# A change to a kernel

A Trainium2 kernel in raw Bass. Each change is traced through the code before it is run; then its result is given, and at the end why.

## The inputs

From the reference program:

~~~python
D_MODEL = 2048
BATCH = 1
SEQ = 256
DEPTH = 1
DEC_BATCH = 8
DEC_SEQ = 4
PAST_LEN = 1024
PAGE_SIZE = 128
HEAD_DIM = 64
D_MIX = D_MODEL
D_ATT = D_MIX // 4
D_SSD = D_MIX // 2
D_LRU = D_MIX - D_ATT - D_SSD
H_ATT = D_ATT // HEAD_DIM
H_SSD = D_SSD // HEAD_DIM
SSD_GROUPS = 2
SSD_STATE = 128
SSD_CHUNK = 128
CONV_W = 4
SSD_CONV_DIM = D_SSD + 2 * SSD_GROUPS * SSD_STATE
LRU_BLOCKS = D_LRU // HEAD_DIM
LRU_BW = D_LRU // LRU_BLOCKS
LRU_C = 8.0
D_FF = ((8 * D_MODEL // 3 + 127) // 128) * 128
Q_BLOCK = 128
RMS_EPS = 1e-6
IN_SIZES = (D_ATT, D_ATT, D_ATT, H_ATT, D_SSD, SSD_CONV_DIM, H_SSD, D_LRU, D_LRU)
N_IN = sum(IN_SIZES)
kernel_name = "hymba_fox_ssd_rglru_macaron_step"
F32 = jnp.float32
~~~

The reference program's inputs, by name, type and shape:

~~~text
x_prompt: float32 [1, 256, 2048]
x_sample: float32 [8, 4, 2048]
cache_k: float32 [1, 80, 128, 8, 64]
cache_v: float32 [1, 80, 128, 8, 64]
cache_logf: float32 [1, 80, 128, 8]
page_table: int32 [8, 8]
state_ssd: float32 [1, 8, 16, 64, 128]
state_ssd_conv: float32 [1, 8, 3, 1536]
state_lru: float32 [1, 8, 512]
state_lru_conv: float32 [1, 8, 3, 512]
ffn1_norm: float32 [1, 2048]
ffn1_w_gate: float32 [1, 2048, 5504]
ffn1_w_up: float32 [1, 2048, 5504]
ffn1_w_down: float32 [1, 5504, 2048]
mix_norm: float32 [1, 2048]
w_in: float32 [1, 2048, 5144]
fox_b_f: float32 [1, 8]
ssd_conv_w: float32 [1, 4, 1536]
ssd_conv_b: float32 [1, 1536]
ssd_dt_bias: float32 [1, 16]
ssd_a_log: float32 [1, 16]
ssd_d: float32 [1, 16]
ssd_norm: float32 [1, 1024]
lru_conv_w: float32 [1, 4, 512]
lru_conv_b: float32 [1, 512]
lru_w_a: float32 [1, 8, 64, 64]
lru_b_a: float32 [1, 512]
lru_w_x: float32 [1, 8, 64, 64]
lru_b_x: float32 [1, 512]
lru_lambda: float32 [1, 512]
w_out: float32 [1, 2048, 2048]
ffn2_norm: float32 [1, 2048]
ffn2_w_gate: float32 [1, 2048, 5504]
ffn2_w_up: float32 [1, 2048, 5504]
ffn2_w_down: float32 [1, 5504, 2048]
final_norm: float32 [2048]
~~~

## The kernel

This version passes the check below. Parts that the changes do not touch are left out, as marked.

~~~python
from contextlib import ExitStack
import numpy as np
import concourse.bass as bass
from concourse import mybir
F32 = mybir.dt.float32
F32R = mybir.dt.float32r
I32 = mybir.dt.int32
ACT = mybir.ActivationFunctionType
ALU = mybir.AluOpType
AX = mybir.AxisListType
P = 128
D = 2048
KT = D // P
NP_, ND, NT = 256, 8, 4
NS = ND * NT
N = NP_ + NS
DFF = 5504
FT = DFF // P
GROUPS = (15, 15, 13)
HG = max(GROUPS)
EPS = 1e-6
H_ATT, H_SSD, HD, ST = 8, 16, 64, 128
PAGE, PAGES = 128, 8
PAST = PAGE * PAGES
POOLP = 80
VRING = 4
SEGW = 3 * P + NS
CW = 4
HC = CW - 1
XBC, DSSD, DLRU = 1536, 1024, 512
XT_, LT_ = XBC // P, DLRU // P
LRU_C = 8.0
O_Q, O_K, O_V, O_F, O_Z = 0, 512, 1024, 1536, 1544
O_XBC, O_DT, O_G, O_U = 2568, 4104, 4120, 4632
BIG = 1.0e30
MIX = 1
IN_TILES, OUT_TILES = 41, 32
LOADS = 4
R_CW, R_CB, R_LW, R_LB, R_BA, R_BX, R_LAM, R_NRM = 0, 48, 60, 76, 80, 84, 88, 92
NPAR = 100
AT = {}
class Plan:
    def __init__(self, nc, at, end):
        self.nc, self.at, self.end = nc, at, end
    def __call__(self, name, shape, dtype=F32):
        size = 4 * int(np.prod(shape[1:]))
        t = self.nc.alloc_sbuf_tensor_at(name, list(shape), dtype, offset=self.at)
        AT[name] = self.at
        self.at += -(-size // 32) * 32
        assert self.at <= self.end, (name, self.at, self.end)
        return t
def build(nc, I, O):
    ctx = ExitStack()
    sems = {}
    def sem(name):
        if name not in sems:
            sems[name] = ctx.enter_context(nc.semaphore(name))
        return sems[name]
    SB0, SB1 = 4224, 229344
    fixed = Plan(nc, SB0, SB1)
    wraw = fixed("wraw", [P, LOADS, KT * P])
    whi = fixed("whi", [P, 2, KT * P], F32R)
    wlo = fixed("wlo", [P, 2, KT * P], F32R)
    xn_hi = fixed("xn_hi", [P, KT, N], F32R)
    xn_lo = fixed("xn_lo", [P, KT, N], F32R)
    ident = fixed("ident", [P, P])
# ... lines 67 to 72 left out
    bmask = fixed("bmask", [P, ND])
# ... lines 74 to 77 left out
    XAT = fixed.at
    xT = fixed("xT", [P, KT, N])
    ARENA = fixed.at
# ... lines 81 to 133 left out
    LATE = mix.at
# ... lines 135 to 154 left out
    xsn = ep("xsn", [P, 3, DSSD])
    bnat = ep("bnat", [P, 3, 256])
    cbm = ep("cbm", [P, 2, SEGW])
    zT = ep("zT", [P, 8, N])
    lst = ep("lst", [P, 4, 9])
    lseg = ep("lseg", [P, 2, SEGW])
    mseg = ep("mseg", [P, 2, SEGW])
    snew = ep("snew", [P, 2, 512])
    hout = Plan(nc, AT["vpage"], ARENA)("hout", [P, 2, 512])
    bexp = Plan(nc, AT["xn_hi"] + 4 * 4 * N, AT["xn_lo"])("bexp", [P, 2, ND, P], F32R)
    def over(other, name, shape, dtype=F32):
        return Plan(nc, AT[other], SB1)(name, shape, dtype)
    h0 = Plan(nc, AT["xn_lo"] + 4 * 4 * N, AT["ident"])("h0", [P, 4, 512])
    grs = over("lwa", "grs", [P, 3, 2, N])
    m_hi = Plan(nc, AT["lseg"], A1)("m_hi", [P, 8, N], F32R)
    m_lo = Plan(nc, AT["attT"], AT["gT"])("m_lo", [P, 8, N], F32R)
    h0t = over("gT", "h0t", [P, 2, 512])
    sst = over("gT", "sst", [P, 2, 512])
    ys = over("uT", "ys", [P, 1024])
    xw = over("uT", "xw", [P, DSSD], F32R)
    bsp = over("ctmp", "bsp", [P, 256], F32R)
    lrs = over("lwa", "lrs", [P, 512])
# ... lines 177 to 180 left out
    bank = [ctx.enter_context(nc.psum_tensor(f"bank{i}", [P, 512], F32)) for i in range(8)]
    STAT = 7
# ... lines 183 to 194 left out
    NORM = {"ffn1": (0, 0, 0), "mix": (1, XO0, 1), "ffn2": (1 + MIX, XA0[1, 0], 2), "final": (2 + MIX, XA0[1, 2] + KT, 3)}
    FN = [NORM["ffn1"][0], NORM["ffn2"][0]]
    def cols(w, k0, nk, c0, width=P):
        rows = w.rearrange("(k p) c -> p k c", p=P)
        return rows[:, k0:k0 + nk, bass.ds(c0, width)]
    def tile_ap(buf, slot, nk):
        return buf[:, slot, 0:nk * P]
    WG = [I["ffn1_w_gate"][0], I["ffn2_w_gate"][0]]
    WU = [I["ffn1_w_up"][0], I["ffn2_w_up"][0]]
    WD = [I["ffn1_w_down"][0], I["ffn2_w_down"][0]]
    IN0, OUT0 = seg["in"], seg["out"]
    T_Q, T_K, T_V, T_X, T_U, T_G, T_Z = 1, 5, 9, 13, 25, 29, 33
    IN_COL = [O_F] + [o + P * j for o, c in ((O_Q, 4), (O_K, 4), (O_V, 4), (O_XBC, 12), (O_U, 4), (O_G, 4), (O_Z, 8))
                      for j in range(c)]
    x_save = nc.dram_tensor("x_save", [P, KT, N], F32, kind="Internal").ap()
    suf_d = nc.dram_tensor("suf_d", [ND, H_ATT, PAST], F32, kind="Internal").ap()
    SC, CS, WDC = 0, 1, 2
    SR = slice(32, 48)
    SQ = [slice(NS * r, NS * (r + 1)) for r in range(4)]
    def sampled(ap):
        return ap.rearrange("p (b t) -> p b t", t=NT)
    def strided(ap, at, *dims):
        return bass.AP(ap.tensor, ap.offset + at, [list(ap.ap[0])] + [list(d) for d in dims])
    def windows(ap, at):
        return strided(ap, at, (HC + NT, ND), (1, NT))
    STEPS = [("in", 0), ("in", 1), ("in", 2), ("gates", 0), ("in", 3), ("gates", 1), ("in", 4), ("gates", 2), ("in", 5)]
# ... lines 221 to 223 left out
    def tile():
        return [("in", next(tiles))]
# ... lines 226 to 230 left out
    STEPS += [("merge_heads", 0), ("keys_end", 1)] + tile() + [("max", 1)] + tile() + [("probs", 1)]
    for what, pages in (("lru_gates", (8, 9)), ("lru_decay", (10,)), ("lru_scan", (11, 12)), ("lru_out", (13,))):
        STEPS += [(what,)] + [("values", n) for n in pages] + tile()
    STEPS += [("values", 14), ("values", 15), ("scale", 1)] + tile() + [("merge_heads", 1)]
    heads = iter(range(H_SSD + 2))
    def ssd(n):
        return [("ssd", next(heads)) for _ in range(n)]
    STEPS += [("turn_x", b) for b in range(3)] + [("scores",), ("hist", 0), ("hist", 1)] + tile()
    STEPS += [("hist", 2), ("hist", 3)] + ssd(2) + tile()
    STEPS += ssd(2) + [("in", IN_TILES), ("merge", 0)]
    outs = iter(range(KT))
    units = iter(range(2 * ND + 1))
    def out(n=1):
        return [("out", next(outs)) for _ in range(n)]
    STEPS += [("decay_s",)]
    for n, h in enumerate(heads):
        j, odd = h // 2 - 2, h % 2
        STEPS += [("ssd", h), ("unit", next(units)), ("sum_prompt" if odd else "gate_prompt", j)]
        STEPS += out() if n % 3 != 2 else []
    for u, more in zip(units, ([("gate_prompt", 7)], [("sum_prompt", 7)] + out(), [])):
        STEPS += [("unit", u)] + more
    STEPS += [("carry",)] + out() + [("groups", 0), ("decay_x",)] + out() + [("groups", 1)] + out() + [("groups", 2)] + out()
    STEPS += [("state", 0), ("state", 1), ("groups", 3)] + out()
    JOB = {}
    for step in STEPS:
        what, i = step[0], step[-1]
        names = {"suffix": [("later",)], "turn_gates": [("nat",), ("dec",)],
                 "turn_kv": [(x, b) for b in range(3) for x in "kv"],
                 "keys": [("kt", u) for u in range(4 * i, 4 * i + 4)] if what == "keys" else [],
                 "probs": [("pt", i, q) for q in range(3)], "merge_heads": [("heads", i)],
                 "lru_gates": [(x, c) for c in range(4) for x in ("r", "i")],
                 "hist": [("hist", i)], "lru_out": [("lru_state",)],
# ... lines 263 to 273 left out
    def page_of(u):
        return (u // 32 * 4 + u % 4) * PAGES + u % 32 // 4
    def key_slot(r):
        return kts[:, r, :] if r < 2 else kvn[:, r - 2, 0:512]
    def value_slot(u):
        w = u - 32
        if w < 0:
            return u % VRING, u // VRING + 1
        slot = w % (2 * VRING)
        return slot, w // (2 * VRING) + 1 + (32 // VRING if slot < VRING else 0)
    def in_bank(t):
        return bank[t % 2 if t else 4]
    def side(*name):
        return bank[5 + JOB[name] % 3]
    def claim(pe, *name):
        j = JOB[name]
        if j >= 3:
            pe.wait_ge(sem(f"side_read{j % 3}"), j // 3)
        return side(*name)
    def side_done(*name):
        return sem(f"side_done{JOB[name] % 3}")
    def side_read(*name):
        return sem(f"side_read{JOB[name] % 3}")
    def take(eng, *name):
        eng.wait_ge(side_done(*name), JOB[name] // 3 + 1)
        return side(*name)
    def copied(eng, *name):
        eng.wait_ge(side_read(*name), JOB[name] // 3 + 1)
    def h0_of(name, u):
        t = I[name] if name in I else O[name]
        return t[0, 4 * (u % 2):4 * (u % 2) + 4, u // 2 * 2:u // 2 * 2 + 2].rearrange("b e p n -> (e p) b n")
    def copies(ap, n):
        return ap.unsqueeze(1).to_broadcast([ap.shape[0], n, ap.shape[1]])
    def seg_slot(h):
        return mseg[:, h % 3, :] if h % 3 < 2 else mseg3[:]
    def spread(ap, n):
        return ap.unsqueeze(2).to_broadcast([ap.shape[0], ap.shape[1], n])
    def back(ap):
        step, n = ap.ap[-1]
        return bass.AP(ap.tensor, ap.offset + step * (n - 1), [list(d) for d in ap.ap[:-1]] + [[-step, n]])
    def rows_of(blk):
        return P if blk < 2 else NS
    def toks(blk):
        return slice(blk * P, blk * P + rows_of(blk))
    PAIRS = ((slice(0, NP_), 0, slice(0, NP_)), (slice(NP_, 3 * P), 1, slice(P, NP_)),
# ... lines 319 to 321 left out
    def _(sp):
        for r in range(2):
            sp.dma_start(xnat[:, r, :], I["x_prompt"][0, r * P:(r + 1) * P, :]).then_inc(sem(f"x_loaded{r}"), 16)
        sp.dma_start(xnat[0:NS, 2, :], I["x_sample"].rearrange("b t d -> (b t) d")).then_inc(sem("x_loaded2"), 16)
        def load(base, it4, j, src, nk):
            i = base + j + it4
            if not isinstance(i, int) or i >= LOADS:
                sp.wait_ge(sem("lo_done"), i - LOADS + 1)
            elif i == 1:
                sp.wait_ge(sem("x_loaded1"), 16)
            elif i:
                sp.wait_ge(sem(f"raw_ready{i - 1}"), 16)
            slot = (base + j) % LOADS
            sp.dma_start(tile_ap(wraw, slot, nk).rearrange("p (k c) -> p k c", k=nk), src)\
                .then_inc(sem(f"raw_ready{slot}"), 16)
        for f in range(2):
            for g, n in enumerate(GROUPS):
# ... lines 339 to 353 left out
            if f == 0 and MIX:
                sp.wait_ge(sem("lo_done"), IN0 - LOADS + 1)
                win = I["w_in"][0]
                slot = IN0 % LOADS
                to = tile_ap(wraw, slot, KT).rearrange("p (k c) -> p k c", k=KT)
                sp.dma_start(to[:, :, 0:H_ATT], cols(win, 0, KT, O_F, H_ATT)).then_inc(sem("w_small"), 16)
                sp.dma_start(to[:, :, 64:72], cols(win, 0, KT, O_F, H_ATT)).then_inc(sem("w_small"), 16)
                sp.dma_start(to[:, :, 32:48], cols(win, 0, KT, O_DT, H_SSD)).then_inc(sem(f"raw_ready{slot}"), 16)
                wo = I["w_out"][0].rearrange("(a k p) c -> p a k c", a=4, p=P)
                def load_out(part, it4, j):
                    slot = (OUT0 + j) % LOADS
                    sp.wait_ge(sem("lo_done"), it4 + (OUT0 + part * KT + j - LOADS + 1))
                    for a, q in enumerate(((0, 3), (1, 2))[part]):
                        sp.dma_start(wraw[:, slot, a * 512:(a + 1) * 512].rearrange("p (k c) -> p k c", k=4),
                                     wo[:, q, :, bass.ds(it4 * P + j * P, P)])\
                            .then_inc(sem(f"wo_half{slot}" if a else f"raw_ready{slot}"), 16)
                def load_mix(n):
                    if n < IN_TILES:
                        load(IN0, 0, n, cols(win, 0, KT, IN_COL[n], P), KT)
                    else:
                        n -= IN_TILES
                        load_out(n // KT, 0, n % KT)
                def load_page(buf, slot, name, u):
                    at = page_of(u)
                    page = sp.value_load(pid[0:1, at:at + 1], min_val=0, max_val=POOLP - 1)
                    sp.dma_start(buf[:, slot, :],
                                 I[name][0].rearrange("n s h d -> (n s) (h d)")[bass.ds(page * PAGE, PAGE), :])\
                        .then_inc(sem(f"{name}_loaded{slot}"), 16)
                def value_page_free(u):
                    w = u - 32
                    if 4 <= w < 8:
                        sp.wait_ge(sem("scores_read"), 2)
                    elif w >= 8:
                        sp.wait_ge(sem("vpage_used"), u - 2 * VRING + 1)
                    elif u >= VRING:
                        sp.wait_ge(sem("vpage_used"), u - VRING + 1)
                def load_h0(u):
                    sp.dma_start(h0[:, u % 4, :].rearrange("q (j n) -> q j n", j=4), h0_of("state_ssd", u))\
                        .then_inc(sem(f"h0_loaded{u % 4}"), 16)
                AHEAD = LOADS - 1
# ... lines 394 to 396 left out
                for step in STEPS:
# ... lines 398 to 418 left out
                        sp.dma_start(O[po][0, 0, :, c], hout[0:HC, i % 2, :]).then_inc(sem(f"hist_stored{i % 2}"), 16)
                        sp.dma_start(O[so][0].rearrange("b w c -> (b w) c")[:, c], hout[HC:HC + HC * ND, i % 2, :])\
                            .then_inc(sem(f"hist_stored{i % 2}"), 16)
                        if i == 3:
                            for q in range(2):
                                sp.wait_ge(sem(f"hist_stored{q}"), 64)
                            sp.wait_ge(sem("lru_done"), 1)
                            sp.dma_start(xT[:], x_save).then_inc(sem("x_back"), 16)
                    elif what == "merge":
                        sp.wait_ge(sem("merged"), 8)
                        for u in range(4):
                            load_h0(u)
                    elif what == "unit" and i:
                        u = i - 1
                        copied(sp, "up", u)
                        sp.dma_start(h0_of("ssd_state_sample", u), snew[:, u % 2, :].rearrange("q (j n) -> q j n", j=4))\
                            .then_inc(sem(f"snew_stored{u % 2}"), 16)
                        if u + 4 < 2 * ND:
                            load_h0(u + 4)
# ... lines 438 to 454 left out
    def _(pool):
        pool.memset(ident[:], 0.0).then_inc(sem("ident_zero"), 1)
        pool.memset(ones[:], 1.0).then_inc(sem("const_ready"), 1)
        pool.wait_ge(sem("ident_zero"), 1)
# ... lines 459 to 504 left out
        def sum_square(n, k):
            pool.wait_ge(sem("squared"), n * KT + k + 1)
            if isinstance(k, int) and k == 0:
                if n:
                    pool.wait_ge(sem("stat_ready"), n)
                pool.tensor_copy(ssum[:], sq[:, 0, :]).then_inc(sem("summed"), 1)
            else:
                raise AssertionError
        def sum_rest(n, k, odd):
            pool.wait_ge(sem("squared"), n * KT + k + 1)
            pool.wait_ge(sem("summed"), n * KT + k)
            pool.tensor_tensor(ssum[:], ssum[:], sq[:, odd, :], ALU.add).then_inc(sem("summed"), 1)
        def sums(n):
            sum_square(n, 0)
            sum_rest(n, 1, 1)
            with pool.Fori(1, KT // 2) as it:
                sum_rest(n, it * 2, 0)
                sum_rest(n, it * 2 + 1, 1)
# ... lines 523 to 557 left out
        KO, VO = [O["k_prompt"][0, 0], O["k_sample"][0]], [O["v_prompt"][0, 0], O["v_sample"][0]]
# ... lines 559 to 611 left out
    def _(pe):
# ... lines 613 to 628 left out
        pe.wait_ge(sem("x_kept2"), 1)
        pe.transpose(bank[2][0:P, 0:64], gnat[:], ident[0:64, 0:64]).then_inc(sem("gains_turned"), 1)
        def turn_histories():
            pe.wait_ge(sem("params_loaded"), 8 * 16)
# ... lines 633 to 639 left out
                pe.transpose(bank[4][:, 384 + c * ND:384 + (c + 1) * ND], h0n[:, c * P:(c + 1) * P], ident[0:ND, 0:ND])
            pe.wait_ge(sem("tables_ready"), 1)
            pe.wait_ge(sem("fold_ready"), 1)
            for r in range(4):
                m = pe.matmul(bank[4][32 * r:32 * r + 32, 416:420], tris[0:NS, :], fold[:], start=True, stop=True)
            m.then_inc(sem("hist_turned"), 1)
        def stat(n):
            pe.wait_ge(sem("summed"), (n + 1) * KT)
            pe.matmul(bank[STAT][:, 0:N], ones[:], ssum[:], start=True, stop=True).then_inc(sem("stat_ready"), 1)
        def products(out, slot, k, nk, rhs_hi, rhs_lo):
            hi = whi[:, slot, k * P:(k + 1) * P]
            lo = wlo[:, slot, k * P:(k + 1) * P]
            pe.matmul(out, hi, rhs_hi, start=k == 0, stop=False)
            pe.matmul(out, lo, rhs_hi, start=False, stop=False)
            return pe.matmul(out, hi, rhs_lo, start=False, stop=k == nk - 1)
        def up_pair(f, base, it4, m, first_norm):
            for j in range(2):
                i = base + it4 + 2 * m + j
                pe.wait_ge(sem("lo_done"), i + 1)
                for k in range(KT):
                    if first_norm and j == 0:
                        pe.wait_ge(sem("xn_ready"), FN[f] * KT + k + 1)
                    last = products(bank[(base + 2 * m + j) % 4][:, 0:N], (base + j) % 2, k, KT,
                                    xn_hi[:, k, :], xn_lo[:, k, :])
                last.then_inc(sem("w_used"), 1)
                if first_norm and j == 1 - f:
                    stat(FN[f])
        def mix_tensor():
            def one_row(rows, r, n=P):
                return ident[rows, r:r + 1].to_broadcast([rows.stop - rows.start, n])
            def turn(out, src, n=P):
                return pe.transpose(out, src, ident[0:n, 0:n])
            def turn_copies(out, src, many, n=P):
                if many == 1:
                    return turn(out, src, n)
                for r in range(many):
                    m = pe.matmul(out[r * NS:(r + 1) * NS, :], src, ident[0:n, 0:n], start=True, stop=True)
                return m
            def in_tile(t):
                i = IN0 + t
                pe.wait_ge(sem("lo_done"), i + 1)
                if t >= 3:
                    pe.wait_ge(sem("in_taken"), t - 1)
                for k in range(KT):
                    if t == 0:
                        pe.wait_ge(sem("xn_ready"), KT + k + 1)
                    last = products(in_bank(t)[:, 0:N], i % 2, k, KT, xn_hi[:, k, :], xn_lo[:, k, :])
                last.then_inc(sem("w_used"), 1)
                if t == 0:
                    stat(1)
            def prompt_pv(h):
                to = claim(pe, "pv", h)[(h % 2) * HD:(h % 2 + 1) * HD, :]
                at = (h % 2) * 384
                v = slice(512 + h * HD, 512 + (h + 1) * HD)
                copied(pe, "p", h)
                pe.matmul(to[:, 0:P], kvn[:, 0, v], pts[:, at:at + P], start=True, stop=True)
                pe.matmul(to[:, P:NP_], kvn[:, 0, v], pts[:, at + P:at + NP_], start=True, stop=False)
                m = pe.matmul(to[:, P:NP_], kvn[:, 1, v], pts[:, at + NP_:at + 384], start=False, stop=True)
                m.then_inc(side_done("pv", h), 1)
# ... lines 699 to 713 left out
            def ssd_y(j):
# ... lines 715 to 721 left out
                    pe.matmul(to[:, P:NP_], xsn[:, 0, c], m[:, P:NP_], start=True, stop=False)
                for to, c, m in halves:
                    pe.matmul(to[:, P:NP_], xsn[:, 1, c], m[:, NP_:3 * P], start=False, stop=True)
                for to, c, m in halves:
                    last = pe.matmul(to[:, NP_:N], xsn[0:NS, 2, c], m[0:NS, 3 * P:SEGW], start=True, stop=True)
                last.then_inc(side_done("y", j), 1)
            def out_tile(part, n, it4, first):
                i = OUT0 + part * KT + n + it4
                pe.wait_ge(sem("lo_done"), i + 1)
                if not (first and part == 0 and n < 2):
                    pe.wait_ge(sem("x_added"), XO0 + part * KT + n + it4 - 1)
                for k in range(8):
                    if first and part == 0 and n == 0 and k in (0, 4):
                        pe.wait_ge(sem("merged"), k + 4)
                    if part == 0:
                        rhs = [x[:, k + 8 * (k >= 4), :] for x in (xn_hi, xn_lo)]
                    else:
                        rhs = [x[:, k, :] for x in (m_hi, m_lo)]
                    last = products(bank[n % 2][:, 0:N], (OUT0 + n) % 2, k, 8, *rhs)
                last.then_inc(sem("w_used"), 1)
            for step in STEPS:
                what, i = step[0], step[-1]
# ... lines 744 to 765 left out
                elif what == "turn_kv":
                    for b in range(3):
                        for x, src in (("k", kT), ("v", attT)):
                            to = claim(pe, x, b)
                            pe.wait_ge(sem("in_taken"), T_V if x == "k" else T_X)
                            for j in range(4):
                                m = turn(to[0:rows_of(b), j * P:(j + 1) * P], src[:, j, toks(b)])
# ... lines 773 to 870 left out
                elif what == "turn_x":
                    pe.wait_ge(sem("conv_silu"), 3)
                    for half in range(2):
                        to = claim(pe, "x", i, half)
                        for c in range(4):
                            src = xsT[:, 4 * half + c, toks(i)]
                            m = turn_copies(to[:, c * P:(c + 1) * P], src, 1 if i < 2 else 4)
                        m.then_inc(side_done("x", i, half), 1)
                    to = claim(pe, "b", i)
                    for c in range(2):
# ... lines 881 to 900 left out
                elif what == "state":
                    to = claim(pe, "state", i)
                    pe.wait_ge(sem("xw_ready"), 1)
                    for j in range(4):
                        c = 4 * i + j
                        for b in range(2):
                            m = pe.matmul(to[:, j * P:(j + 1) * P], xsn[:, b, c * P:(c + 1) * P], bnat[:, b, i * ST:(i + 1) * ST],
                                          start=b == 0, stop=b == 1)
                    m.then_inc(side_done("state", i), 1)
                elif what == "unit":
                    if i < 2 * ND:
                        to = claim(pe, "ht", i)
                        pe.wait_ge(sem(f"h0_loaded{i % 4}"), 16 * (i // 4 + 1))
                        for j in range(4):
                            m = turn(to[:, j * P:(j + 1) * P], h0[:, i % 4, j * P:(j + 1) * P])
                        m.then_inc(side_done("ht", i), 1)
                    if i:
                        u = i - 1
                        c, b0 = u // 2, 4 * (u % 2)
                        to = claim(pe, "up", u)
                        pe.wait_ge(sem("bexp_ready"), 2)
                        pe.matmul(to[:, :], xw[:, c * P:(c + 1) * P], bexp[:, c // 4, b0:b0 + 4, :],
                                  start=True, stop=True).then_inc(side_done("up", u), 1)
                        copied(pe, "ht", u)
                        for q in range(4):
                            m = pe.matmul(bank[2 + c // 4][NS * q:NS * (q + 1), c % 4 * P:(c % 4 + 1) * P],
                                          cpad[:, c // 4, b0 + q, :], h0t[:, u % 2, q * P:(q + 1) * P],
                                          start=b0 == 0, stop=b0 > 0)
                        m.then_inc(sem("h0t_used"), 1)
                elif what == "carry":
                    to = claim(pe, "ys")
# ... lines 932 to 940 left out
                elif step == ("groups", 0):
                    to = claim(pe, "mean")
                    pe.wait_ge(sem("gsq_ready"), 1)
                    pe.matmul(to[:, 0:2 * NS], ones[:], gsq[:].rearrange("p g t -> p (g t)"), start=True, stop=True)\
                        .then_inc(side_done("mean"), 1)
            pe.wait_ge(sem("merged"), 16)
            for j in range(4):
                out_tile(1, j, 0, True)
# ... lines 949 to 951 left out
        for f in range(2):
            if f:
                mix_tensor()
            for g, n in enumerate(GROUPS):
# ... lines 956 to 970 left out
                base = seg["down", f, g]
                def down(it4, j, first):
                    i = base + it4 + j
                    pe.wait_ge(sem("lo_done"), i + 1)
                    if first:
                        pe.wait_ge(sem("gated"), ff0 + n - 1 + (j >= 2))
# ... lines 977 to 983 left out
                    last.then_inc(sem("w_used"), 1)
# ... lines 985 to 1006 left out
    def _(act):
# ... lines 1008 to 1022 left out
        def square(n, k, odd, wait_pool):
            if wait_pool:
                act.wait_ge(sem("summed"), n * KT + k - 1)
            act.activation(sq[:, odd, :], xT[:, bass.ds(k, 1), :].rearrange("p o t -> p (o t)"), ACT.Square)\
                .then_inc(sem("squared"), 1)
        def hi(base, it4, j, nk):
            i = base + it4 + j
            slot = (base + j) % LOADS
            act.wait_ge(sem(f"raw_ready{slot}"), 16 * ((base + j) // LOADS + 1) + it4 * 4)
            if not isinstance(i, int) or i >= 2:
                act.wait_ge(sem("w_used"), i - 1)
            act.copy(tile_ap(whi, (base + j) % 2, nk), tile_ap(wraw, slot, nk)).then_inc(sem("hi_done"), 1)
# ... lines 1035 to 1043 left out
        def silu(ff, par):
            act.wait_ge(sem("scaled"), ff + 1)
            act.activation(sg[:, par, :], sg[:, par, :], ACT.Silu).then_inc(sem("silu_done"), 1)
        def root(n):
            act.wait_ge(sem("mean_ready"), n + 1)
            act.activation(rs[:, 1, :], rs[:, 0, :], ACT.Ln).then_inc(sem("root_step"), 1)
            act.wait_ge(sem("root_step"), 2 * n + 1)
            act.activation(rs[:, 1, :], rs[:, 1, :], ACT.Exp, scale=-0.5).then_inc(sem("root_step"), 1)
        def round_x(n, k):
            act.activation(xn_hi[:, bass.ds(k, 1), :].rearrange("p o t -> p (o t)"),
                           xT[:, bass.ds(k, 1), :].rearrange("p o t -> p (o t)"), ACT.Copy,
                           scale=gains[:, n, bass.ds(k, 1)]).then_inc(sem("xhi_ready"), 1)
        X_DONE = [0, XO0, XO0 + OUT_TILES, XA0[1, 2] + KT]
        def finish_x(n, k, odd, wait_pool):
            if wait_pool:
                act.wait_ge(sem("summed"), n * KT + k - 1)
            act.wait_ge(sem("x_added"), k + (X_DONE[n] - KT + 1))
            if n < 3:
                round_x(n, k)
            square(n, k, odd, False)
        def mix_scalar():
            def hi_mix(n):
                if n < IN_TILES:
                    hi(IN0, 0, n, KT)
                else:
                    n -= IN_TILES
                    act.wait_ge(sem(f"wo_half{(OUT0 + n) % LOADS}"), 16 * (n // 4 + 1))
                    hi(OUT0, 0, n, 8)
# ... lines 1072 to 1074 left out
            for step in STEPS:
# ... lines 1076 to 1083 left out
                        act.wait_ge(sem("in_taken"), T_Z + 4 * q + 4)
# ... lines 1085 to 1167 left out
                        act.wait_ge(sem(f"hist_stored{i % 2}"), 32)
                    act.copy(hout[0:HC + HC * ND, i % 2, :], src[0:HC + HC * ND, :]).then_inc(side_read("hist", i), 1)
                elif what == "lru_scan":
                    act.wait_ge(sem("lru_square"), 4)
                    act.activation(uT[:], uT[:], ACT.Sqrt).then_inc(sem("lru_root"), 1)
                elif what == "lru_out":
                    act.wait_ge(sem("in_taken"), T_Z)
                    act.activation(gT[:], gT[:], ACT.Gelu_apprx_tanh).then_inc(sem("g_ready"), 1)
                elif what == "merge":
                    act.wait_ge(sem("w_used"), IN0 + IN_TILES)
                    copied(act, "heads", 1)
                    act.copy(xn_hi[:, 0:4, :], attT[:]).then_inc(sem("m_rounded"), 1)
                    act.wait_ge(sem("lru_done"), 1)
                    act.copy(xn_hi[:, 12:16, :], gT[:]).then_inc(sem("m_rounded"), 1)
                elif what == "ssd":
                    if i < H_SSD:
                        copied(act, "acs", i)
                        w, s = lseg[:, i % 2, 0:3 * P], lseg[0:NS, i % 2, 3 * P:]
                        act.activation(w, w, ACT.Exp)
# ... lines 1187 to 1189 left out
                elif what == "state":
                    src = take(act, "state", i)
                    act.wait_ge(sem("h0t_used"), 2 * ND)
                    act.copy(sst[:, i, :], src[:, :]).then_inc(side_read("state", i), 1)
                elif what == "unit" and i < 2 * ND:
                    src = take(act, "ht", i)
# ... lines 1196 to 1199 left out
                    act.wait_ge(sem("gated_y"), i + 1)
                    act.activation(zT[:, i, 0:NP_], xsT[:, i, 0:NP_], ACT.Square).then_inc(sem("y_squared"), 1)
                elif what == "carry":
                    act.wait_ge(sem("gated_y"), 9)
# ... lines 1204 to 1219 left out
            with act.Fori(1, KT // 4) as it:
                for j in range(4):
                    act.wait_ge(sem(f"wo_half{(OUT0 + j) % LOADS}"), it * 16 + 16 * 5)
                    hi(OUT0 + KT, it * 4, j, 8)
                    finish_x(2, it * 4 + (j - 2), j % 2, True)
# ... lines 1225 to 1285 left out
    def _(dve):
# ... lines 1287 to 1309 left out
        def scale_y(k, added):
            dve.wait_ge(sem("x_added"), added)
            dve.tensor_scalar(yT[:, bass.ds(k, 1), :].rearrange("p o t -> p (o t)"),
                              xT[:, bass.ds(k, 1), :].rearrange("p o t -> p (o t)"), gains[:, 3, bass.ds(k, 1)], None,
                              ALU.mult).then_inc(sem("y_gained"), 1)
        def split_x(n, k):
            dve.wait_ge(sem("xhi_ready"), n * KT + k + 1)
            dve.scalar_tensor_tensor(out=xn_lo[:, bass.ds(k, 1), :].rearrange("p o t -> p (o t)"),
                                     in0=xT[:, bass.ds(k, 1), :].rearrange("p o t -> p (o t)"),
                                     scalar=gains[:, n, bass.ds(k, 1)],
                                     in1=xn_hi[:, bass.ds(k, 1), :].rearrange("p o t -> p (o t)").bitcast(F32),
                                     op0=ALU.mult, op1=ALU.subtract).then_inc(sem("xn_ready"), 1)
        def lo(base, it4, j, nk):
            i = base + it4 + j
            dve.wait_ge(sem("hi_done"), i + 1)
            s = (base + j) % 2
            dve.tensor_tensor(tile_ap(wlo, s, nk), tile_ap(wraw, (base + j) % LOADS, nk),
                              tile_ap(whi, s, nk).bitcast(F32), ALU.subtract).then_inc(sem("lo_done"), 1)
        def pre(i, bk, ff, par):
            dve.wait_ge(sem("w_used"), i + 1)
            if not isinstance(ff, int) or ff >= 2:
                dve.wait_ge(sem("gated"), ff - 1)
            dve.tensor_tensor(sg[:, par, :], bank[bk][:, 0:N], rs[:, 2, :], ALU.mult).then_inc(sem("scaled"), 1)
        def gate(i, bk, ff, par, slot):
            dve.wait_ge(sem("w_used"), i + 1)
# ... lines 1335 to 1347 left out
        def add_x(i, bk, n_add, before, k, scale):
            dve.wait_ge(sem("w_used"), i + 1)
            if before is not None:
                dve.wait_ge(sem("x_added"), before)
            xk = xT[:, bass.ds(k, 1), :].rearrange("p o t -> p (o t)")
            dve.scalar_tensor_tensor(out=xk, in0=bank[bk][:, 0:N], scalar=scale, in1=xk, op0=ALU.mult,
                                     op1=ALU.add).then_inc(sem("x_added"), 1)
        class Chain:
            n = 0
            def __call__(self, instruction):
                instruction.then_inc(sem("chain"), 1)
                self.n += 1
                dve.wait_ge(sem("chain"), self.n)
        chain = Chain()
        def absolute(e, v):
            dve.scalar_tensor_tensor(out=e, in0=v, scalar=-1.0, in1=v, op0=ALU.mult, op1=ALU.max)\
                .then_inc(sem("abs_ready"), 1)
        def softplus(v, e, s, p, q, nth):
            softplus_start(e, s, p, q, nth)
            softplus_end(v, s, p, q)
        def softplus_start(e, s, p, q, nth):
            dve.wait_ge(sem("exp_ready"), nth)
            chain(dve.tensor_scalar(s, e, 2.0, None, ALU.add))
            chain(dve.reciprocal(s, s))
            chain(dve.tensor_tensor(s, s, e, ALU.mult))
            chain(dve.tensor_tensor(p, s, s, ALU.mult))
            chain(dve.tensor_scalar(q, p, 1.0 / 17, None, ALU.mult))
        def softplus_end(v, s, p, q):
            for c in range(15, 1, -2):
                chain(dve.scalar_tensor_tensor(out=q, in0=q, scalar=1.0 / c, in1=p, op0=ALU.add, op1=ALU.mult))
            chain(dve.scalar_tensor_tensor(out=q, in0=q, scalar=1.0, in1=s, op0=ALU.add, op1=ALU.mult))
            chain(dve.tensor_scalar(v, v, 0.0, None, ALU.max))
            chain(dve.scalar_tensor_tensor(out=v, in0=q, scalar=2.0, in1=v, op0=ALU.mult, op1=ALU.add))
# ... lines 1381 to 1388 left out
        def keep_histories():
            dve.wait_ge(sem("hist_turned"), 1)
            dve.tensor_copy(params[:], bank[6][:, 0:NPAR])
            dve.tensor_copy(histT[:].rearrange("p c h -> p (c h)"), bank[4][:, 0:384])
            dve.tensor_copy(h0T[:].rearrange("p c b -> p (c b)"), bank[4][:, 384:416])
            dve.tensor_copy(masks[:].rearrange("p g (b t) -> p (g b) t", t=NT),
                            bank[4][:, 416:420].unsqueeze(1).to_broadcast([P, 2 * ND, NT])).then_inc(sem("masks_step"), 1)
        def out_add(n, part):
            dve.wait_ge(sem("w_used"), OUT0 + part * KT + n + 1)
            if part:
                dve.wait_ge(sem("x_added"), XO0 + n + 1)
            elif n == 0:
                dve.wait_ge(sem("x_back"), 16)
            dve.tensor_tensor(xT[:, n, :], xT[:, n, :], bank[n % 2][:, 0:N], ALU.add).then_inc(sem("x_added"), 1)
        def mix_vector():
            rms = rs[:, 2, :]
            def take_in(t):
                dve.wait_ge(sem("w_used"), IN0 + t + 1)
# ... lines 1407 to 1413 left out
                        .then_inc(sem("in_taken"), 1)
                elif t < T_K:
                    dve.scalar_tensor_tensor(out=qT[:, t - T_Q, :], in0=acc, scalar=HD ** -0.5, in1=rms, op0=ALU.mult,
                                             op1=ALU.mult).then_inc(sem("in_taken"), 1)
                elif t < T_X:
                    to = kT[:, t - T_K, :] if t < T_V else attT[:, t - T_V, :]
                    dve.tensor_tensor(to, acc, rms, ALU.mult).then_inc(sem("in_taken"), 1)
# ... lines 1421 to 1425 left out
                    dve.tensor_tensor(to, acc, rms, ALU.mult).then_inc(sem("in_taken"), 1)
# ... lines 1427 to 1434 left out
                dve.tensor_tensor(windows(r, 2 * HC + NP_), sampled(acc[:, NP_:N]), sampled(rms[:, NP_:N]), ALU.mult).then_inc(sem("in_taken"), 1)
                dve.wait_ge(sem("in_taken"), t + 1)
# ... lines 1437 to 1456 left out
                def by_head(ap):
                    return ap.rearrange("p (h c) -> p h c", c=HD)
# ... lines 1459 to 1474 left out
            def lo_mix(n):
                if n < IN_TILES:
                    lo(IN0, 0, n, KT)
                else:
                    lo(OUT0, 0, n - IN_TILES, 8)
# ... lines 1480 to 1483 left out
            for step in STEPS:
# ... lines 1485 to 1512 left out
                    dve.wait_ge(sem("in_taken"), 1)
# ... lines 1514 to 1643 left out
                elif what == "turn_x":
                    n = P
                    for half in range(2):
                        src = take(dve, "x", i, half)
                        dve.tensor_tensor(xsn[0:n, i, half * 512:(half + 1) * 512].rearrange("p (h c) -> p h c", c=HD),
                                          src[0:n, :].rearrange("p (h c) -> p h c", c=HD),
                                          spread(nat[0:n, i, 32 + 8 * half:40 + 8 * half], HD), ALU.mult)\
                            .then_inc(side_read("x", i, half), 1)
                    src = take(dve, "b", i)
                    dve.tensor_copy(bnat[0:n, i, :], src[0:n, 0:256]).then_inc(side_read("b", i), 1)
# ... lines 1654 to 1663 left out
                elif what == "merge":
                    dve.wait_ge(sem("m_rounded"), 1)
                    dve.tensor_tensor(xn_lo[:, 0:4, :], attT[:], xn_hi[:, 0:4, :].bitcast(F32), ALU.subtract)\
                        .then_inc(sem("merged"), 4)
                    dve.wait_ge(sem("m_rounded"), 2)
                    dve.tensor_tensor(xn_lo[:, 12:16, :], gT[:], xn_hi[:, 12:16, :].bitcast(F32), ALU.subtract)\
                        .then_inc(sem("merged"), 4)
                elif what == "ssd":
                    if i < H_SSD:
# ... lines 1673 to 1687 left out
                        out_add(i - 1, 0)
                    lo_mix(IN_TILES + i + 1)
                elif what == "decay_x":
                    for b in range(2):
                        xv = xsn[:, b, :].rearrange("p (h c) -> p h c", c=HD)
                        m = dve.tensor_tensor(xv, xv, spread(nat[:, b, 96 + 32:96 + 48], HD), ALU.mult)
                    m.then_inc(sem("xw_ready"), 1)
                elif what == "decay_s":
                    for g in range(2):
                        dve.tensor_tensor(bexp[:, g, :, :], copies(bsp[:, g * ST:(g + 1) * ST].bitcast(F32), ND),
                                          spread(bmask[:], ST), ALU.mult).then_inc(sem("bexp_ready"), 1)
                elif what == "unit":
                    if i:
                        u = i - 1
                        src = take(dve, "up", u)
                        if u >= 2:
                            dve.wait_ge(sem(f"snew_stored{u % 2}"), 16 * (u // 2))
                        for j in range(4):
                            cs = slice(j * P, (j + 1) * P)
                            m = dve.scalar_tensor_tensor(out=snew[:, u % 2, cs], in0=h0[:, u % 4, cs],
# ... lines 1708 to 1711 left out
                elif what == "carry":
                    dve.wait_ge(sem("h0t_used"), 2 * ND)
                    for g in range(2):
                        dve.tensor_tensor(ys[:, g * 512:(g + 1) * 512].rearrange("p (h c) -> p h c", c=HD),
                                          bank[2 + g][:, :].rearrange("p (h c) -> p h c", c=HD),
                                          spread(nat_e[:, 32 + 8 * g:40 + 8 * g], HD), ALU.mult).then_inc(sem("ys_ready"), 1)
                    src = take(dve, "ys")
                    dve.tensor_tensor(xsT[:, 0:8, NP_:N], xsT[:, 0:8, NP_:N],
                                      src[:, 0:8 * NS].rearrange("p (j t) -> p j t", t=NS), ALU.add)\
                        .then_inc(side_read("ys"), 1)
                    copied(dve, "ys")
                    dve.tensor_tensor(xsT[:, 0:8, NP_:N], xsT[:, 0:8, NP_:N], zT[:, :, NP_:N], ALU.mult)\
                        .then_inc(sem("gated_y"), 1)
                    dve.wait_ge(sem("y_squared"), 9)
                    dve.tensor_reduce(gsq[:], zT[:, :, NP_:N].rearrange("p (g j) t -> p g t j", g=2), AX.X, ALU.add)\
                        .then_inc(sem("gsq_ready"), 1)
                elif what == "gate_prompt":
                    if i == 0:
                        dve.wait_ge(sem("z_silu"), 2)
                    dve.tensor_tensor(xsT[:, i, 0:NP_], xsT[:, i, 0:NP_], zT[:, i, 0:NP_], ALU.mult)\
                        .then_inc(sem("gated_y"), 1)
                elif step == ("groups", 0):
                    v, y, z = (grs[:, c] for c in range(3))
                    dve.wait_ge(sem("prompt_mean"), 8)
                    dve.wait_ge(sem("lru_stored"), 32)
                    dve.tensor_scalar(v[:, :, 0:NP_], bank[4][:, :].rearrange("p (g t) -> p g t", g=2), 1.0 / 512, EPS,
                                      ALU.mult, ALU.add)
                    src = take(dve, "mean")
                    dve.tensor_scalar(v[:, :, NP_:N], src[:, 0:2 * NS].rearrange("p (g t) -> p g t", g=2), 1.0 / 512, EPS,
# ... lines 1741 to 1754 left out
                elif step == ("groups", 3):
                    for g in range(2):
                        dve.wait_ge(sem("m_rounded"), g + 3)
                        dve.tensor_tensor(m_lo[:, 4 * g:4 * g + 4, :], zT[:, 4 * g:4 * g + 4, :],
                                          m_hi[:, 4 * g:4 * g + 4, :].bitcast(F32), ALU.subtract).then_inc(sem("merged"), 4)
            out_add(KT - 1, 0)
            for j in range(1, 4):
# ... lines 1762 to 1852 left out
_OUTS = {
# ... lines 1854 to 1861 left out
_INS = ["x_prompt", "x_sample", "cache_k", "cache_v", "cache_logf", "page_table", "state_ssd", "state_ssd_conv",
# ... lines 1863 to 1866 left out
def kernel(**inputs):
    import concourse.bacc as _bacc
    from concourse.bass_utils import run_bass_kernel_spmd as _run
    nc = _bacc.Bacc("TRN2", target_bir_lowering=False, num_devices=1, dynamic_dma_scratch_size=4096)
    arrays = {k: np.ascontiguousarray(inputs[k]) for k in _INS}
    I = {k: nc.dram_tensor(k, a.shape, mybir.dt.from_np(a.dtype), kind="ExternalInput").ap() for k, a in arrays.items()}
    O = {k: nc.dram_tensor("out_" + k, shape, F32, kind="ExternalOutput").ap() for k, shape in _OUTS.items()}
    build(nc, I, O)
    r = _run(nc, [arrays], core_ids=[0])
    return tuple(r.results[0]["out_" + k] for k in _OUTS)
~~~

## The check

Each version is built for the chip and then run in the instruction-level simulator with its race detector on. The run must end, and the outputs must be finite and agree with the reference within bounds. A version can fail by a data race, a semaphore race, a deadlock, NaN or inf, wrong values, a read of memory that it has not written, or a refusal by the build. The simulator fills memory that was never written with NaN and refuses most reads of bytes that still belong to an earlier tile.

## Change 1, to the kernel above

~~~diff
--- before.py
+++ after.py
@@ -161,10 +161,10 @@
     mseg = ep("mseg", [P, 2, SEGW])
     snew = ep("snew", [P, 2, 512])
     hout = Plan(nc, AT["vpage"], ARENA)("hout", [P, 2, 512])
-    bexp = Plan(nc, AT["xn_hi"] + 4 * 4 * N, AT["xn_lo"])("bexp", [P, 2, ND, P], F32R)
+    bexp = Plan(nc, AT["wraw"], AT["whi"])("bexp", [P, LOADS, KT * P], F32R)
     def over(other, name, shape, dtype=F32):
         return Plan(nc, AT[other], SB1)(name, shape, dtype)
-    h0 = Plan(nc, AT["xn_lo"] + 4 * 4 * N, AT["ident"])("h0", [P, 4, 512])
+    h0 = wraw[:, :, 1024:1536]
     grs = over("lwa", "grs", [P, 3, 2, N])
     m_hi = Plan(nc, AT["lseg"], A1)("m_hi", [P, 8, N], F32R)
     m_lo = Plan(nc, AT["attT"], AT["gT"])("m_lo", [P, 8, N], F32R)
@@ -237,20 +237,20 @@
         return [("ssd", next(heads)) for _ in range(n)]
     STEPS += [("turn_x", b) for b in range(3)] + [("scores",), ("hist", 0), ("hist", 1)] + tile()
     STEPS += [("hist", 2), ("hist", 3)] + ssd(2) + tile()
-    STEPS += ssd(2) + [("in", IN_TILES), ("merge", 0)]
+    STEPS += [("merge", 0)] + ssd(2) + [("in", IN_TILES)]
     outs = iter(range(KT))
     units = iter(range(2 * ND + 1))
     def out(n=1):
         return [("out", next(outs)) for _ in range(n)]
-    STEPS += [("decay_s",)]
     for n, h in enumerate(heads):
         j, odd = h // 2 - 2, h % 2
-        STEPS += [("ssd", h), ("unit", next(units)), ("sum_prompt" if odd else "gate_prompt", j)]
-        STEPS += out() if n % 3 != 2 else []
-    for u, more in zip(units, ([("gate_prompt", 7)], [("sum_prompt", 7)] + out(), [])):
-        STEPS += [("unit", u)] + more
+        STEPS += [("ssd", h)] + ([("unit", next(units))] if n >= 2 else []) + [("sum_prompt" if odd else "gate_prompt", j)]
+        STEPS += out() if n < 2 or n % 3 != 1 else []
+        STEPS += [("decay_s",)] if n == 0 else []
+    STEPS += [("unit", next(units)), ("gate_prompt", 7)] + out() + [("unit", next(units)), ("sum_prompt", 7)]
+    STEPS += [("unit", next(units))] + out() + [("unit", u) for u in units]
     STEPS += [("carry",)] + out() + [("groups", 0), ("decay_x",)] + out() + [("groups", 1)] + out() + [("groups", 2)] + out()
-    STEPS += [("state", 0), ("state", 1), ("groups", 3)] + out()
+    STEPS += [("state", 0), ("state", 1), ("groups", 3)]
     JOB = {}
     for step in STEPS:
         what, i = step[0], step[-1]
@@ -302,6 +302,8 @@
     def h0_of(name, u):
         t = I[name] if name in I else O[name]
         return t[0, 4 * (u % 2):4 * (u % 2) + 4, u // 2 * 2:u // 2 * 2 + 2].rearrange("b e p n -> (e p) b n")
+    def masked_b(g, half):
+        return bexp[:, 2 * g + half, 1536:2048].rearrange("p (b n) -> p b n", b=4)
     def copies(ap, n):
         return ap.unsqueeze(1).to_broadcast([ap.shape[0], n, ap.shape[1]])
     def seg_slot(h):
@@ -425,7 +427,7 @@
                             sp.wait_ge(sem("lru_done"), 1)
                             sp.dma_start(xT[:], x_save).then_inc(sem("x_back"), 16)
                     elif what == "merge":
-                        sp.wait_ge(sem("merged"), 8)
+                        sp.wait_ge(sem("lo_done"), IN0 + IN_TILES)
                         for u in range(4):
                             load_h0(u)
                     elif what == "unit" and i:
@@ -646,12 +648,14 @@
         def stat(n):
             pe.wait_ge(sem("summed"), (n + 1) * KT)
             pe.matmul(bank[STAT][:, 0:N], ones[:], ssum[:], start=True, stop=True).then_inc(sem("stat_ready"), 1)
-        def products(out, slot, k, nk, rhs_hi, rhs_lo):
+        def products(out, slot, k, nk, rhs_hi, rhs_lo, nth=None):
+            nth = k if nth is None else nth
             hi = whi[:, slot, k * P:(k + 1) * P]
             lo = wlo[:, slot, k * P:(k + 1) * P]
-            pe.matmul(out, hi, rhs_hi, start=k == 0, stop=False)
+            pe.matmul(out, hi, rhs_hi, start=nth == 0, stop=False)
             pe.matmul(out, lo, rhs_hi, start=False, stop=False)
-            return pe.matmul(out, hi, rhs_lo, start=False, stop=k == nk - 1)
+            return pe.matmul(out, hi, rhs_lo, start=False, stop=nth == nk - 1)
+        LAST_K = [0, 1, 2, 3, 12, 13, 14, 15] + list(range(4, 12))
         def up_pair(f, base, it4, m, first_norm):
             for j in range(2):
                 i = base + it4 + 2 * m + j
@@ -680,10 +684,12 @@
                 pe.wait_ge(sem("lo_done"), i + 1)
                 if t >= 3:
                     pe.wait_ge(sem("in_taken"), t - 1)
-                for k in range(KT):
+                for n, k in enumerate(LAST_K if t == IN_TILES - 1 else range(KT)):
                     if t == 0:
                         pe.wait_ge(sem("xn_ready"), KT + k + 1)
-                    last = products(in_bank(t)[:, 0:N], i % 2, k, KT, xn_hi[:, k, :], xn_lo[:, k, :])
+                    last = products(in_bank(t)[:, 0:N], i % 2, k, KT, xn_hi[:, k, :], xn_lo[:, k, :], n)
+                    if t == IN_TILES - 1 and n == 7:
+                        last.then_inc(sem("outer_used"), 1)
                 last.then_inc(sem("w_used"), 1)
                 if t == 0:
                     stat(1)
@@ -728,7 +734,9 @@
             def out_tile(part, n, it4, first):
                 i = OUT0 + part * KT + n + it4
                 pe.wait_ge(sem("lo_done"), i + 1)
-                if not (first and part == 0 and n < 2):
+                if first and part == 0 and n < 2:
+                    pe.wait_ge(sem("in_taken"), IN_TILES)
+                else:
                     pe.wait_ge(sem("x_added"), XO0 + part * KT + n + it4 - 1)
                 for k in range(8):
                     if first and part == 0 and n == 0 and k in (0, 4):
@@ -918,8 +926,8 @@
                         u = i - 1
                         c, b0 = u // 2, 4 * (u % 2)
                         to = claim(pe, "up", u)
-                        pe.wait_ge(sem("bexp_ready"), 2)
-                        pe.matmul(to[:, :], xw[:, c * P:(c + 1) * P], bexp[:, c // 4, b0:b0 + 4, :],
+                        pe.wait_ge(sem("bexp_ready"), 4)
+                        pe.matmul(to[:, :], xw[:, c * P:(c + 1) * P], masked_b(c // 4, u % 2),
                                   start=True, stop=True).then_inc(side_done("up", u), 1)
                         copied(pe, "ht", u)
                         for q in range(4):
@@ -1174,7 +1182,7 @@
                     act.wait_ge(sem("in_taken"), T_Z)
                     act.activation(gT[:], gT[:], ACT.Gelu_apprx_tanh).then_inc(sem("g_ready"), 1)
                 elif what == "merge":
-                    act.wait_ge(sem("w_used"), IN0 + IN_TILES)
+                    act.wait_ge(sem("outer_used"), 1)
                     copied(act, "heads", 1)
                     act.copy(xn_hi[:, 0:4, :], attT[:]).then_inc(sem("m_rounded"), 1)
                     act.wait_ge(sem("lru_done"), 1)
@@ -1694,8 +1702,10 @@
                     m.then_inc(sem("xw_ready"), 1)
                 elif what == "decay_s":
                     for g in range(2):
-                        dve.tensor_tensor(bexp[:, g, :, :], copies(bsp[:, g * ST:(g + 1) * ST].bitcast(F32), ND),
-                                          spread(bmask[:], ST), ALU.mult).then_inc(sem("bexp_ready"), 1)
+                        for half in range(2):
+                            dve.tensor_tensor(masked_b(g, half), copies(bsp[:, g * ST:(g + 1) * ST].bitcast(F32), 4),
+                                              spread(bmask[:, 4 * half:4 * half + 4], ST), ALU.mult)\
+                                .then_inc(sem("bexp_ready"), 1)
                 elif what == "unit":
                     if i:
                         u = i - 1
@@ -1728,6 +1738,7 @@
                 elif what == "gate_prompt":
                     if i == 0:
                         dve.wait_ge(sem("z_silu"), 2)
+                    copied(dve, "y", i)
                     dve.tensor_tensor(xsT[:, i, 0:NP_], xsT[:, i, 0:NP_], zT[:, i, 0:NP_], ALU.mult)\
                         .then_inc(sem("gated_y"), 1)
                 elif step == ("groups", 0):
~~~

### Trace

1. Diff, in order.
- `bexp` becomes an F32R name over all of `wraw` ([128, 4, 2048]). `h0` becomes the view `wraw[:, :, 1024:1536]`.
- STEPS: merge moves before heads 2 and 3 and `("in", 41)`. `decay_s`, units and outs are redistributed.
- `masked_b(g, half)` is slot 2g+half, columns 1536:2048.
- SP merge waits for `lo_done` instead of `merged`.
- `products` gains `nth`. `LAST_K` orders tile 40, and `outer_used` is new.
- `out_tile` 0 and 1 wait for `in_taken` 41.
- The PE unit waits for `bexp_ready` 4. ACT merge waits for `outer_used`. DVE `decay_s` makes four writes. `gate_prompt` adds `copied(dve, "y", i)`.

2. Space and shape. `wraw` holds 4·2048·4 = 32768 bytes per partition, and `bexp` asks for exactly 32768, ending at `AT["whi"]`. `h0[:, u % 4, :]` is 512 floats, as before. `masked_b` gives [128, 4, 128]; `copies(..., 4)` and `spread(bmask[:, 4*half:4*half+4], ST)` give the same shape. The DVE writes it as F32R, and the matmul streams 512 columns into one bank. These operands fit.

3. Does `masked_b` pick the right samples? For u=0, c=0, b0=0: slot 0, mask columns 0:4. For u=7, c=3, b0=4: slot 1, columns 4:8. For u=15, c=7: slot 3, group 1, columns 4:8. This equals the old `bexp[:, c // 4, b0:b0 + 4, :]`. Four increments meet the wait for 4.

4. Do weight loads overwrite the new residents? Output tiles load `a * 512:(a + 1) * 512` with a in 0, 1, so columns 0:1024, and `hi`/`lo` with nk=8 read the same. h0 takes 1024:1536 and bexp 1536:2048, so the three ranges are disjoint. The input tiles fill all 2048 columns. The last is tile 40; its load is followed by `hi` (waits `raw_ready`), then `lo` (waits `hi_done`), then `lo_done` = IN0+41. SP waits for exactly that before `load_h0`. The DVE writes bexp after its own `lo` of tile 40, which had waited for ACT's read. Closed by `sp.wait_ge(sem("lo_done"), IN0 + IN_TILES)`.

5. At the other end, ffn2 loads full slots again. Its first tile is number OUT0+32 and waits for `lo_done` ≥ OUT0+29, so the `lo` of output tile 28. The DVE issues that after every unit; its unit 16 did `take(dve, "up", 15)`, which PE raises after every h0 transpose and every bexp matmul. The DVE's own h0 reads precede it in its FIFO. No overwrite.

6. h0 reload: `copied(sp, "up", u)` precedes `load_h0(u + 4)` into slot u%4. PE transposed that slot before "up" u, and the DVE's read of h0 ends at that `side_read`. The end of the DVE unit is left out, but neither the slot nor the protocol altered.

7. Early merge: may ACT overwrite `xn_hi` chunks 0:4 and 12:16 while PE runs tile 40? `LAST_K` begins 0,1,2,3,12,13,14,15, and the increment is on the third matmul of n=7 (k=15). The Trainium skill's TensorE page states that matmuls complete in program order, so `outer_used` covers both `rhs_hi` and `rhs_lo` reads of those eight chunks. What remains reads 4..11. DVE's `xn_lo` writes follow `m_rounded`, hence `outer_used`. `start` is at n=0 and `stop` at n=15, so the sum covers all 16 chunks once.

8. Could the early merge deadlock? ACT needs `outer_used` (PE step in 40), heads 1 and `lru_done`, all earlier. PE tile 40 needs `lo_done` IN0+41 and `in_taken` 39. `take_in` is partly left out and the DVE's in-step body is left out, but tile 40's operands must precede the old ssd(2) as well. ACT's wait for `in_taken` 41 is at an unseen place. `("in", 41)` still follows heads 2 and 3. No cycle is visible.

9. `gT` is overlaid by `h0t`. The old SP wait on `merged` 8 ordered DVE's merge read of gT before ACT's first h0t write. That wait is gone; what orders it now? PE's out 0 is at n=0 and waits `merged` 4 at k=0 and 8 at k=4. Unit 0 is at n=2. PE's transposes for unit 0 follow, and ACT's `take(act, "ht", 0)` follows them. This suspicion closes at `pe.wait_ge(sem("merged"), k + 4)`.

10. Bank 0 holds tile 40 (40%2=0), and out 0 also writes bank 0. Previously the first unit's wait on bexp lay in between. Now `pe.wait_ge(sem("in_taken"), IN_TILES)` orders it, and `("in", 41)` stands before out 0 for the DVE. Out 1 uses bank 1, tile 39, taken earlier. Out 2 waits `x_added` XO0+1, which DVE gives at step out 1.

11. Counting STEPS. Heads 4..17 give n=0..13. Outs fall at n=0,1,2,3,5,6,8,9,11,12: ten. After gate 7 comes the eleventh, and after unit 14 the twelfth. Four follow carry, groups 0, 1 and 2, making 16. Units: 12 at n=2..13 (0..11), then 12, 13, 14, then 15 and 16: 17. Prompt pairs j=0..6 come in the loop, 7 after. `decay_s` at n=0 precedes unit 1, the first reader of bexp.

12. The out after groups 3 is gone. DVE at out 15 adds tile 14 and does `lo_mix` for part 1 tile 0; ACT's `hi` for it needs `w_used` OUT0+15, so tile 14 done. After the steps, `out_add(KT - 1, 0)` adds tile 15. Part 1 tile 0 waits `x_added` XO0+15 and `merged` 16. All counts hold.

13. `gate_prompt` without a preceding unit for n=0: xsT chunk 0 gets y 0. The Vector page says the DRAIN does not make a same-engine read after write safe and that a semaphore does; `copied(dve, "y", i)` supplies it. `ssd_y` is partly left out; with 18 head steps, y j belongs to step 2j+3, and gate j comes at 2j+4, gate 7 after step 17. The wait is met by earlier work. The `side_read` ring admits job j+3 only after job j is read, so no other increment can stand in.

14. `xw`, `bsp` and `cpad` are written before `decay_s` in the old order and still are. Banks 2 and 3 get each c's pair of units consecutively, start at b0=0, so no accumulation is cut. `ys` and `sst` still wait `h0t_used` 16.

15. Weighing. No fault was found. The riskiest access is the h0 and bexp data inside the live `wraw` slots, closed by `lo_done` IN0+41 before and by the 1024-column limit during the output tiles. Next is h0t over gT, closed by PE's `merged` wait. The residual doubt is in unseen lines that might alias `wraw`. The forecast is a pass.

Verdict before the run: it passes the check (chance of passing: 83 in 100).

### Result

The version passed the check. It also gave the right result on a Trainium2 chip.

## Why change 1 passed

A near version failed with a data race:

~~~text
RaceCondition: Single-core race (core 0)
READ(xsT_114) without proper synchronization with prior op WRITE(xsT_114) which is DVE instruction #911, but this READ is only synchronized with DVE instructions through #910.
[cut]
~~~

From that version to this one:

~~~diff
--- before.py
+++ after.py
@@ -1739,4 +1739,5 @@
                     if i == 0:
                         dve.wait_ge(sem("z_silu"), 2)
+                    copied(dve, "y", i)
                     dve.tensor_tensor(xsT[:, i, 0:NP_], xsT[:, i, 0:NP_], zT[:, i, 0:NP_], ALU.mult)\
                         .then_inc(sem("gated_y"), 1)
~~~

The weak place is `gate_prompt`. It reads `xsT[:, i, 0:NP_]`, which a DVE instruction of the heads wrote shortly before, also on the DVE. The change moves the units two head steps later, so fewer DVE waits lie between that write and the gate.

The Trainium skill's page on the Vector engine states the rule: queue order does not make a same-engine read after write safe; a semaphore does. `copied(dve, "y", i)` is that semaphore. It waits for the `side_read` of job `("y", i)`, a count that the ring keeps unambiguous, since `claim` admits the job three later only after this one is read.

The near version lacks only that line. Its message reports a READ of `xsT_114` after the WRITE by DVE instruction #911, synchronized only through #910: one instruction short. The message does not name the reader; likely it is the gate's `tensor_tensor`, because the added wait stands directly before it and the run then passes. Which wait covered this read in the passing kernel is not printed in full; likely waits met in the merge or the units.

The trace in hindsight. The forecast was right. Step 13 decided it: it named the same-engine read after write and the line that closes it, though its "y j belongs to step 2j+3" rested on left-out lines.

Step 10 is false in "Previously the first unit's wait on bexp lay in between": on PE that wait stands under `if i:`, so unit 0 never had it. Unit 0 waited for `h0_loaded0`, which SP raised only after `merged` 8.

Steps 6, 8 and 14 rested partly on left-out lines: the end of the DVE unit, the step of the ACT wait on `in_taken`, the writers of `xw`, `bsp` and `cpad`. The pass settles those doubts for the simulator, and the chip run gave the right values.

To carry over. When steps are reordered on the Vector engine's queue, check each in-place read whose producer is on the same engine: work that used to sit between them may have carried the only wait, and the read then needs a wait that covers its producer, or an explicit drain.
